# A change to a kernel

A Trainium2 kernel in raw Bass. Each change is traced through the code before it is run; then its result is given, and at the end why.

## The inputs

From the reference program:

~~~python
D_MODEL = 2048
BATCH = 1
SEQ = 256
DEPTH = 1
N_MIXERS = 2
EPS = 1e-6
ML_HEADS = 8
ML_DQK = 128
ML_DV = 256
ML_CHUNK = 64
GATE_CAP = 15.0
SW_HEADS = 32
SW_KV_HEADS = 4
SW_HEAD_DIM = 64
SW_WINDOW = 128
SW_BLOCK = 128
D_FF = 5632
CONV_WIDTH = 3
kernel_name = "hybrid_mlstm_swa_convffn_adaln"
_drawn_inputs = setup_inputs
def setup_inputs(seed: int = 0) -> dict:
    key = jax.random.key(seed)
    ks = jax.random.split(key, 24)
    D, F = D_MODEL, D_FF
    H = ML_HEADS
    ml_in = 2 * H * ML_DQK + 2 * H * ML_DV + 2 * H
    sw_in = (SW_HEADS + 2 * SW_KV_HEADS) * SW_HEAD_DIM
    def nrm(k, shape, scale):
        return jax.random.normal(k, shape, jnp.float32) * scale
    f_bias = jnp.linspace(3.0, 6.0, H, dtype=jnp.float32)
    gate_bias = jnp.concatenate([nrm(ks[4], (H,), 0.1), f_bias + nrm(ks[5], (H,), 0.1)])
    return {
        "x": nrm(ks[0], (BATCH, SEQ, D), 1.0),
        "c": nrm(ks[1], (BATCH, D), 1.0),
        "l0_w_mod": nrm(ks[2], (D, 6 * D), 0.5 * D ** -0.5),
        "l0_b_mod": nrm(ks[3], (6 * D,), 0.01),
        "l0_w_in": nrm(ks[6], (D, ml_in), D ** -0.5),
        "l0_gate_bias": gate_bias,
        "l0_h_norm": 1.0 + nrm(ks[7], (H * ML_DV,), 0.02),
        "l0_w_out": nrm(ks[8], (H * ML_DV, D), (H * ML_DV) ** -0.5),
        "l0_w_up": nrm(ks[9], (D, 2 * F), D ** -0.5),
        "l0_conv_w": nrm(ks[10], (CONV_WIDTH, 2 * F), CONV_WIDTH ** -0.5),
        "l0_conv_b": nrm(ks[11], (2 * F,), 0.01),
        "l0_w_down": nrm(ks[12], (F, D), F ** -0.5),
        "l1_w_mod": nrm(ks[13], (D, 6 * D), 0.5 * D ** -0.5),
        "l1_b_mod": nrm(ks[14], (6 * D,), 0.01),
        "l1_w_qkv": nrm(ks[15], (D, sw_in), D ** -0.5),
        "l1_q_norm": 1.0 + nrm(ks[16], (SW_HEAD_DIM,), 0.02),
        "l1_k_norm": 1.0 + nrm(ks[17], (SW_HEAD_DIM,), 0.02),
        "l1_sinks": nrm(ks[18], (SW_HEADS,), 1.0),
        "l1_w_out": nrm(ks[19], (SW_HEADS * SW_HEAD_DIM, D), (SW_HEADS * SW_HEAD_DIM) ** -0.5),
        "l1_w_up": nrm(ks[20], (D, 2 * F), D ** -0.5),
        "l1_conv_w": nrm(ks[21], (CONV_WIDTH, 2 * F), CONV_WIDTH ** -0.5),
        "l1_conv_b": nrm(ks[22], (2 * F,), 0.01),
        "l1_w_down": nrm(ks[23], (F, D), F ** -0.5),
    }
def setup_inputs(seed=0):
    import zlib
    import numpy as np
    out = dict(_drawn_inputs(seed))
    spreads = {}
    factors = {'l0_b_mod': 4.938, 'l0_h_norm': 78.974, 'l0_conv_b': 87.613}
    for name, (base, spread) in spreads.items():
        noise = np.random.default_rng([zlib.crc32(name.encode()), seed]).standard_normal(out[name].shape)
        drawn = base * np.exp(spread * noise) if base else spread * noise
        out[name] = __import__('jax').numpy.asarray(drawn.astype(out[name].dtype))
    for name, factor in factors.items():
        out[name] = (out[name] * factor).astype(out[name].dtype)
    return out
~~~

## The kernel

This version passes the check below. Parts that the changes do not touch are left out, as marked.

~~~python
import concourse.bass as bass
from concourse import mybir
from contextlib import ExitStack
def hybrid_mlstm_convffn_adaln_kernel(nc, x_d, c_d, w_mod, b_mod, w_in, gate_bias, h_norm, w_out,
                                      w_up, conv_w, conv_b, w_down, out_d):
    f32 = mybir.dt.float32
    f32r = mybir.dt.float32r
    ALU = mybir.AluOpType
    ACT = mybir.ActivationFunctionType
    ds = bass.ds
    P = 128
    SEQ, D = x_d.shape[1], x_d.shape[2]
    TB = SEQ // P
    KT = D // P
    H = gate_bias.shape[0] // 2
    DV = h_norm.shape[0] // H
    DK = (w_in.shape[1] - 2 * H * DV - 2 * H) // (2 * H)
    F = w_down.shape[0]
    FT = F // P
    COL_K, COL_V, COL_O, COL_G = H * DK, 2 * H * DK, 2 * H * DK + H * DV, 2 * H * DK + 2 * H * DV
    EPS, GATE_CAP = 1e-6, 15.0
    QUARTER = 512
# ... lines 23 to 25 left out
    assert (TB, KT, DK, DV, H) == (2, 16, 128, 256, 8) and FT == 44
    K_FIRST = 6
    PAIRS = (K_FIRST // 2, (KT - K_FIRST) // 2)
    PASS = ([("V", j) for j in range(4)] + [("O", j) for j in range(4)]
            + [("K", 0), ("K", 1), ("Q", 0), ("Q", 1)],
            [("K", 0), ("K", 1), ("Q", 0), ("Q", 1)]
            + [(kind, j) for j in range(4) for kind in "VO"])
    STRIPS = len(PASS[0])
# ... lines 34 to 40 left out
    for n in CHUNKS:
        U_UP.append(u)
        U_DOWN.append(u + 2 * n)
        u += 3 * n
    N_UNITS = u
    F_TILE = [0, 16, 32]
    OUT_ORDER = [(0, 0), (0, 1), (0, 2), (1, 0), (1, 1), (1, 2), (0, 3), (1, 3)] \
        + [(q, g) for q in (2, 3) for g in range(4)]
    PAIR0 = F_TILE
    C_SH1, C_SC1, C_G1, C_SH2, C_SC2, C_G2 = (D * n for n in range(6))
    MOD_ORDER = [C_SC1, C_SH1, C_G1, C_SC2, C_SH2, C_G2]
    M0_COLS, M1_COLS = K_FIRST * P, (KT - K_FIRST) * P
    MODS_ALONE = 2 * KT
    MOD_SLOT = [V_PASS1 + p for p in (5, 7, 8, 10, 12, 13, 15, 17, 18)] \
        + [V_VO + e for e in (0, 1, 3, 4, 6, 8, 9, 11, 13, 14, 16, 18, 19, 21, 23, 24, 26, 28, 29, 31, 33, 34,
                              36, 38)] \
        + [V_OUT + f for f in (2, 4, 5, 7, 9, 10, 12, 13, 15, 17, 19, 21, 23, 26, 28)]
    assert len(MOD_SLOT) == 3 * KT
    MOD_WIDE = 2 * KT
    WIDE_LOADS = KT // 4
# ... lines 61 to 67 stand in the diff
        KB = 1024
        BASE = (nc.sbuf_base + 63) // 64 * 64
        def place(name, shape, offset, dt=f32):
            return nc.alloc_sbuf_tensor_at(name, shape, dt, offset=BASE + offset)
        raw = place("raw", [P, 4, UNIT], 0)
        mod_raw = place("mod_raw", [P, 2, UNIT], 32 * KB)
        m0 = place("m0", [P, 8, 2 * M0_COLS], 0)
        m1 = place("m1", [P, 3, M1_COLS], 32 * KB)
        w_hi = place("w_hi", [P, 4, HALF], 48 * KB, f32r)
# ... lines 77 to 100 stand in the diff
        weights = place("weights", [P, 384], 104 * KB)
        probs = place("probs", [P, 384], 104 * KB + 1536)
# ... lines 103 to 109 stand in the diff
        neg_b = place("neg_b", [H, SEQ], 116 * KB)
        a_row = place("a_row", [H, SEQ], 117 * KB)
        neg_m = place("neg_m", [H, SEQ], 118 * KB)
        em_row = place("em_row", [H, SEQ], 119 * KB)
        y_acc = place("y_acc", [P, TB, D], 184 * KB)
        conv_gate = place("conv_gate", [P, 2, SEQ], 80 * KB)
        conv_val = place("conv_val", [P, 2, SEQ], 82 * KB)
        act_full = place("act_full", [P, 2, SEQ], 84 * KB)
        up_sum = place("up_sum", [P, 2, SEQ], 86 * KB)
        ident = place("ident", [P, P], tail)
        ones = place("ones", [P, P], tail + 512)
        mask = place("mask", [P, SEQ], tail + KB)
        wg_hi = place("wg_hi", [P, 2 * H * KT], tail + 2 * KB, f32r)
        wg_lo = place("wg_lo", [P, 2 * H * KT], tail + 3 * KB, f32r)
        wg_raw = place("wg_raw", [P, KT, 2 * H], tail + 5 * KB)
        F_ROW0 = 8 * H
        m_row = place("m_row", [H, SEQ], tail + 5 * KB)
        ones_row = place("ones_row", [H, SEQ], tail + 4 * KB)
        y_tmp = place("y_tmp", [P, TB, QUARTER], tail + 2 * KB)
        cT = place("cT", [P, KT], tail + 6144)
        hnT = place("hnT", [P, KT], tail + 6208)
# ... lines 131 to 143 stand in the diff
        wg_in = sem("wg_in")
        consts_made = sem("consts_made")
        pool_step = sem("pool_step")
        m0_in = [sem(f"m0_in{s}") for s in range(8)]
        m0_used, m0_summed = sem("m0_used"), sem("m0_summed")
        m1_in = [sem(f"m1_in{s}") for s in range(3)]
        m1_used = sem("m1_used")
        half_in = [sem(f"half_in{s}") for s in range(8)]
        raw_in = [sem(f"raw_in{s}") for s in range(4)]
        raw_done = sem("raw_done")
        w_hi_made = sem("w_hi_made")
        half_done = sem("half_done")
        evac0, seeded, evac1 = sem("evac0"), sem("seeded"), sem("evac1")
        mod_in = [sem(f"mod_in{s}") for s in range(2)]
        wide_in = [sem(f"wide_in{s}") for s in range(2)]
        mod_done = sem("mod_done")
        acc_cleared = sem("acc_cleared")
        acc_first = [sem(f"acc_first{s}") for s in range(2)]
        acc_ready = [sem(f"acc_ready{s}") for s in range(2)]
        colsum_done = sem("colsum_done")
# ... lines 164 to 166 left out
        sc_made = sem("sc_made")
        sq_made = sem("sq_made")
        ms_made = sem("ms_made")
        rstd_made = sem("rstd_made")
        xn_made = sem("xn_made")
        xT_ready = sem("xT_ready")
        xT_copied = sem("xT_copied")
        ss_summed, eps_set = sem("ss_summed"), sem("eps_set")
        y_last, z_made, diag_made, rstd_row, t_made = (sem("y_last"), sem("z_made"), sem("diag_made"),
                                                       sem("rstd_row"), sem("t_made"))
        hm_hi_made, hm_scaled, hm_made = sem("hm_hi_made"), sem("hm_scaled"), sem("hm_made")
        wg_hi_made, wg_made = sem("wg_hi_made"), sem("wg_made")
        g_ready, f_copied = sem("g_ready"), sem("f_copied")
        gb_scaled = sem("gb_scaled")
        th_made, ef_made, lf_made = sem("th_made"), sem("ef_made"), sem("lf_made")
        b_made, a_made, m_made, nm_made, em_made = (sem("b_made"), sem("a_made"), sem("m_made"),
                                                    sem("nm_made"), sem("em_made"))
        aem_ready, aem_made = sem("aem_ready"), sem("aem_made")
        g_summed = sem("g_summed")
# ... lines 186 to 192 stand in the diff
        den_step, rden_made = sem("den_step"), sem("rden_made")
        h_ss_made, h_ms_made, h_rstd_made = sem("h_ss_made"), sem("h_ms_made"), sem("h_rstd_made")
        h_scale_made = sem("h_scale_made")
        hT_ready, tanh_made, sig_made = sem("hT_ready"), sem("tanh_made"), sem("sig_made")
        gated_made, o_hi_made, o_made = sem("gated_made"), sem("o_hi_made"), sem("o_made")
        y_scaled = sem("y_scaled")
        x_added = sem("x_added")
        conv_base, tap1_made = sem("conv_base"), sem("tap1_made")
        silu_made, act_hi_made, prod_made = sem("silu_made"), sem("act_hi_made"), sem("prod_made")
        pair_done = sem("pair_done")
        out_stored = sem("out_stored")
        RAW0 = 8
        SUM_BANK = (3, 0)
        def m0_adds(i):
            return (1,) if i % 2 == 0 else (0, 1)
        def m0_added(i):
            return sum(len(m0_adds(j)) for j in range(i + 1)), sum(2 - len(m0_adds(j)) for j in range(i + 1))
        def mod_place(k):
            if MOD_WIDE <= k < 3 * KT:
                j = k - MOD_WIDE
                if j % 4 >= 2:
                    return mod_wide[:, j % 2, :], wide_in[j % 2], j // 4 + 1
                return mod_raw[:, j % 2, :], mod_in[j % 2], MOD_WIDE // 2 + j // 4 + 1
            return mod_raw[:, k % 2, :], mod_in[k % 2], k // 2 + 1 - (WIDE_LOADS if k >= 3 * KT else 0)
        def strip_of(vh):
            n = int(vh >= V_PASS1)
            m, kp = divmod(vh - n * V_PASS1, PAIRS[n])
            return n, n * STRIPS + m, n * PAIRS[0] + kp
        def strip_banks(m):
            return 4 + 2 * (m % 2)
        def strip_sums(n, m):
# ... lines 224 to 230 stand in the diff
            return ps[:, strip_banks(m) + b, :].rearrange("p (h d) -> p h d", h=2)
        def head_at(e, offset):
            h, rest = divmod(e - offset, E_HEAD)
            return h if rest == 0 and 0 <= h < H else None
        def wait_from_1(engine, semaphore, count):
            if count > 0:
                engine.wait_ge(semaphore, count)
        def mod_rows(t):
            return ds(t * P, P)
        def a_src(w, col):
            return w[:, ds(col, P)].rearrange("(k p) n -> p k n", p=P)
        def b_src(w, row, col):
            return w[ds(row, 4 * P), ds(col, QUARTER)].rearrange("(k p) n -> p k n", p=P)
        block = ctx.enter_context(nc.Block())
        @block.sync
        def _(sp):
            def load(use, src, shape_k, plus=0):
                sp.wait_ge(raw_done, plus * 2 + 2 * use + 2)
                sp.sem_inc(sp_began, 1)
# ... lines 250 to 282 left out
            def load_half(vh):
                n, m, kp = strip_of(vh)
                kind, j = PASS[n][m - n * STRIPS]
                col = STRIP_COL[kind] + QUARTER * j
# ... lines 287 to 290 left out
                sp.dma_start(raw[:, vh // 2 % 4, (vh % 2) * HALF:(vh % 2 + 1) * HALF]
                             .rearrange("p (k n) -> p k n", k=2),
                             w_in[2 * kp * P:2 * (kp + 1) * P, col:col + QUARTER]
# ... lines 294 to 316 left out
            for r in range(16):
# ... lines 318 to 324 left out
                load(U_OUT + r, b_src(w_out, 4 * P * g, QUARTER * q), 4)
# ... lines 326 to 334 left out
            def load_down_chunk(n, first):
                for q in range(first, 4):
                    for r in range(CHUNKS[n] // 4):
                        load(U_DOWN[n] + q * (CHUNKS[n] // 4) + r,
                             b_src(w_down, P * F_TILE[n] + 4 * P * r, QUARTER * q), 4)
# ... lines 340 to 358 left out
            for q in range(4):
                for t in range(TB):
                    sp.wait_ge(x_added, 2 + 2 * (4 + q) + t + 1)
                    sp.dma_start(out_d[0, t * P:(t + 1) * P, q * QUARTER:(q + 1) * QUARTER],
                                 x[:, t, q * QUARTER:(q + 1) * QUARTER]).then_inc(out_stored, 16)
            sp.wait_ge(out_stored, 16 * 4 * TB)
        @block.gpsimd
        def _(pool):
# ... lines 367 to 371 left out
            nc.gpsimd.memset(ident[:], 0.0).then_inc(pool_step, 1)
            nc.gpsimd.memset(mask[:], 0.0).then_inc(pool_step, 1)
            pool.wait_ge(pool_step, 2)
            nc.gpsimd.affine_select(out=ident[:], in_=ident[:], compare_op=ALU.not_equal, fill=1.0,
# ... lines 376 to 380 left out
            nc.gpsimd.memset(ones[:], 1.0).then_inc(consts_made, 1)
# ... lines 382 to 389 left out
            nc.gpsimd.tensor_scalar(ms, ss, 1.0 / D, EPS, ALU.mult, ALU.add).then_inc(ms_made, 1)
# ... lines 391 to 397 left out
                .then_inc(wg_in, 16)
            pool.wait_ge(wg_in, 16)
            for j in range(4):
                src = wg_raw[:, j // 2 * 8:j // 2 * 8 + 8, j % 2 * H:(j % 2 + 1) * H]
                hi = wg_hi[:, j * 8 * H:(j + 1) * 8 * H].rearrange("p (k h) -> p k h", h=H)
                lo = wg_lo[:, j * 8 * H:(j + 1) * 8 * H].rearrange("p (k h) -> p k h", h=H)
                nc.gpsimd.tensor_copy(hi, src).then_inc(wg_hi_made, 1)
                pool.wait_ge(wg_hi_made, j + 1)
                nc.gpsimd.tensor_tensor(lo, src, hi.bitcast(f32), ALU.subtract).then_inc(wg_made, 1)
            def head(h):
                pool.wait_ge(h_ss_made, 2 * h + 2)
                nc.gpsimd.tensor_scalar(h_ms, h_ss, 1.0 / DV, EPS, ALU.mult, ALU.add)\
                         .then_inc(h_ms_made, 1)
                pool.wait_ge(h_ms_made, h + 1)
                nc.gpsimd.tensor_tensor(h_rstd, h_ms, minus_half, ALU.pow)\
                         .then_inc(h_rstd_made, 1)
                pool.wait_ge(h_rstd_made, h + 1)
                wait_from_1(pool, gated_made, 2 * h)
                nc.gpsimd.tensor_tensor(h_scale, h_rstd, rden, ALU.mult).then_inc(h_scale_made, 1)
# ... lines 417 to 424 stand in the diff
            clear_acc(4)
            for h in range(5, H):
                head(h)
            def add_y(i):
                for t in range(TB):
                    pool.wait_ge(y_scaled, 4 + 2 * i + t + 1)
                    part = x[:, t, ds(i * QUARTER, QUARTER)]
                    nc.gpsimd.tensor_tensor(part, part, y_tmp[:, t, :], ALU.add).then_inc(x_added, 1)
            for t in range(TB):
                pool.wait_ge(x_in[t], 32)
            nc.gpsimd.memset(ss_quarter[:, :, 4], EPS).then_inc(eps_set, 1)
            with pool.Fori(0, 3) as i:
                add_y(i)
            pool.wait_ge(colsum_done, 5)
            clear_acc(5)
            pool.wait_ge(ss_summed, 1)
            nc.gpsimd.tensor_tensor(rstd, ms, minus_half, ALU.pow).then_inc(rstd_made, 1)
            for n, tiles in enumerate(CHUNKS):
                with pool.Fori(0, tiles // 2) as i:
                    for k in range(2):
# ... lines 445 to 448 left out
                        nc.gpsimd.tensor_tensor(act_full[:, k, :], conv_gate[:, k, :],
                                                conv_val[:, k, :], ALU.mult).then_inc(prod_made, 1)
# ... lines 451 to 456 left out
        def _(act):
# ... lines 458 to 581 left out
            def copy_g_bc(b, count, bank):
                act.wait_ge(g_summed, count)
                nc.scalar.activation(g_bc[:, b * QUARTER:(b + 1) * QUARTER], ps[:, bank, :],
                                     ACT.Copy).then_inc(g_copied, 1)
            def attend(e):
# ... lines 587 to 607 left out
                if e == 4:
                    act.wait_ge(aem_ready, 1)
                    nc.scalar.activation(a_em[:].rearrange("p a h -> p (a h)"), ps[:, 0, 0:4 * H],
                                         ACT.Copy).then_inc(aem_made, 1)
                h = head_at(e, E_PV + 2)
                if h is not None:
                    act.wait_ge(evac1, 2 * (4 + 2 * (h // 2) + 2))
                    wait_from_1(act, gated_made, 2 * h)
                    nc.scalar.activation(o_sig[:], o_acc[:, h, :, :], ACT.Tanh, scale=0.5)\
                             .then_inc(tanh_made, 1)
                h = head_at(e, E_SCORES + 1)
                if h is not None:
                    act.wait_ge(gaps_made, 2 * h + 2)
                    nc.scalar.activation(weights[:], weights[:], ACT.Exp, scale=-1.0)\
                             .then_inc(exp_made, 1)
                h = head_at(e, E_PV + 1)
                if h is not None:
                    act.wait_ge(rden_made, h + 1)
                    wait_from_1(act, h_scale_made, h)
                    for t in range(TB):
                        nc.scalar.activation(h_junk[:, t, :], ps[:, 2 + t, 0:DV], ACT.Square,
                                             scale=rden[:, t:t + 1], accum_out=h_ss[:, t:t + 1])\
                                 .then_inc(h_ss_made, 1)
                h = head_at(e, E_HT + 1)
                if h is not None:
                    act.wait_ge(hT_ready, h + 1)
                    for j in range(2):
                        nc.scalar.activation(o_hi[:, (2 * h + j) * SEQ:(2 * h + j + 1) * SEQ],
# ... lines 636 to 643 stand in the diff
                if (p - V_VO) % PAIRS[1] == 0:
                    take_strip(STRIPS + 4 + (p - V_VO) // PAIRS[1] - 1)
                attend(p - V_VO)
            def squares(q, t):
                act.wait_ge(x_added, 2 + 2 * q + t + 1)
                if q:
                    act.wait_ge(sq_made, TB + 2 * (q - 1) + t + 1)
                nc.scalar.activation(sq_junk[:, t * QUARTER:(t + 1) * QUARTER],
                                     x[:, t, q * QUARTER:(q + 1) * QUARTER], ACT.Square,
                                     scale=float(D) ** -0.5, accum_out=ss_quarter[:, t, q:q + 1])\
                         .then_inc(sq_made, 1)
            def take_z(q):
                act.wait_ge(xT_ready, KT // 2 + q + 1)
                if q == 2:
                    act.wait_ge(mod_done, 2 + 3 * KT)
                for j in range(4):
                    k = 4 * q + j
                    nc.scalar.activation(xnT[:, k, :],
                                         ps[:, 2 + j // 2, (j % 2) * SEQ:(j % 2 + 1) * SEQ],
                                         ACT.Copy, scale=scale_p[:, k:k + 1]).then_inc(z_made, 1)
            for f in range(33):
# ... lines 665 to 677 left out
                if f in (17, 19, 27):
                    for t in range(TB):
                        squares((17, 19, 27).index(f), t)
                if f in (20, 23, 29):
                    take_z((20, 23, 29).index(f))
# ... lines 683 to 690 left out
            def take_y(n, q):
                if n:
                    act.wait_ge(y_seeded, 2 * (4 * (n - 1) + q) + 2)
                for t in range(TB):
                    nc.scalar.activation(y_acc[:, t, q * QUARTER:(q + 1) * QUARTER],
                                         ps[:, 2 * (q % 2) + t, :], ACT.Copy).then_inc(y_taken, 1)
            def seed_y(n, q):
# ... lines 698 to 702 left out
                for t in range(TB):
                    nc.scalar.activation(ps[:, 2 * (q % 2) + t, :],
                                         y_acc[:, t, q * QUARTER:(q + 1) * QUARTER], ACT.Copy)\
# ... lines 706 to 752 left out
        def _(dve):
# ... lines 754 to 761 left out
            def add_mod(m, tile, plus=0):
# ... lines 763 to 768 left out
                nc.vector.scalar_tensor_tensor(out=part, in0=src,
                                               scalar=cT[:, ds(tile, 1)], in1=part,
                                               op0=ALU.mult, op1=ALU.add).then_inc(mod_done, 1)
# ... lines 772 to 775 left out
            def add_m0(i):
# ... lines 777 to 781 left out
                for j in m0_adds(i):
                    wait_from_1(dve, m0_used, m0_added(i - 1)[0] + m0_adds(i).index(j))
                    nc.vector.scalar_tensor_tensor(out=part, in0=m0[:, i % 8, j * M0_COLS:(j + 1) * M0_COLS],
                                                   scalar=cT[:, rt + j:rt + j + 1], in1=part,
                                                   op0=ALU.mult, op1=ALU.add).then_inc(m0_used, 1)
            def add_m1(i):
# ... lines 788 to 791 left out
                nc.vector.scalar_tensor_tensor(out=part, in0=m1[:, i % 3, :],
                                               scalar=cT[:, i % KT:i % KT + 1], in1=part,
                                               op0=ALU.mult, op1=ALU.add).then_inc(m1_used, 1)
            def modulate_lo(n, first, last):
                for k in range(first, last):
                    dve.wait_ge(hm_hi_made, n * KT + k + 1)
                    nc.vector.tensor_scalar(xnT[:, k, :], xnT[:, k, :], scale_p[:, k:k + 1],
                                            shift_p[:, k:k + 1], ALU.mult, ALU.add)\
# ... lines 800 to 807 left out
            nc.vector.tensor_scalar(gate_b15, gate_b, 1.0 / GATE_CAP, None, ALU.mult)\
# ... lines 809 to 830 left out
            for p in range(V_PASS1, V_VO):
                split_lo(p + 3)
                k = K_FIRST + 4 + 2 * (p - V_PASS1)
                if k < KT:
                    modulate_lo(0, k, k + 2)
                add_due_mods(p)
            def attend(e):
                if e == 1:
                    dve.wait_ge(lf_made, 1)
                    dve.wait_ge(consts_made, 5)
                    nc.vector.tensor_tensor_scan(neg_b[:], ones_row[:], neg_lf[:], 0.0, ALU.mult,
                                                 ALU.add).then_inc(b_made, 1)
                    dve.wait_ge(b_made, 1)
                    nc.vector.scalar_tensor_tensor(out=a_row[:], in0=th_i[:], scalar=GATE_CAP,
                                                   in1=neg_b[:], op0=ALU.mult, op1=ALU.add)\
                             .then_inc(a_made, 1)
                    dve.wait_ge(a_made, 1)
                    nc.vector.tensor_tensor_scan(m_row[:], a_row[:], a_row[:], 0.0, ALU.max, ALU.max)\
                             .then_inc(m_made, 1)
# ... lines 850 to 876 stand in the diff
                                                   op0=ALU.mult, op1=ALU.mult).then_inc(probs_made, 1)
                h = head_at(e, E_PV + 1)
                if h is not None:
                    dve.wait_ge(pv_done, h + 1)
                    den = ps[:, 2:4, DV]
                    nc.vector.tensor_scalar(neg_den, den, -1.0, None, ALU.mult).then_inc(den_step, 1)
                    dve.wait_ge(den_step, 3 * h + 1)
                    nc.vector.tensor_tensor(den_abs, neg_den, den, ALU.max).then_inc(den_step, 1)
                    dve.wait_ge(den_step, 3 * h + 2)
                    nc.vector.tensor_tensor(den_max, den_abs, a_em[:, 2:4, h], ALU.max)\
                             .then_inc(den_step, 1)
                    dve.wait_ge(den_step, 3 * h + 3)
                    nc.vector.reciprocal(rden, den_max).then_inc(rden_made, 1)
                h = head_at(e, E_PV + 3)
                if h is not None:
                    dve.wait_ge(h_scale_made, h + 1)
                    dve.wait_ge(sig_made, h + 1)
                    wait_from_1(dve, hT_ready, h)
                    for t in range(TB):
                        nc.vector.scalar_tensor_tensor(out=gated[:, t, :], in0=ps[:, 2 + t, 0:DV],
                                                       scalar=h_scale[:, t:t + 1], in1=o_sig[:, t, :],
                                                       op0=ALU.mult, op1=ALU.mult)\
                                 .then_inc(gated_made, 1)
                h = head_at(e, E_HT + 1)
                if h is not None:
                    dve.wait_ge(o_hi_made, 2 * h + 2)
                    for j in range(2):
                        k = 2 * h + j
                        nc.vector.scalar_tensor_tensor(out=o_lo[:, k * SEQ:(k + 1) * SEQ],
                                                       in0=ps[:, 0, j * SEQ:(j + 1) * SEQ],
                                                       scalar=hnT[:, k:k + 1],
                                                       in1=o_hi[:, k * SEQ:(k + 1) * SEQ].bitcast(f32),
                                                       op0=ALU.mult, op1=ALU.subtract)\
                                 .then_inc(o_made, 1)
# ... lines 911 to 914 left out
            def scale_y(yq, unit_end):
                bank = 4 + 2 * (yq % 2)
                dve.wait_ge(half_done, 2 * unit_end + 2)
                dve.wait_ge(g_copied, 4)
                for t in range(TB):
                    dve.wait_ge(x_added, 2 * yq + t + 1)
                    nc.vector.tensor_tensor(y_tmp[:, t, :], ps[:, bank + t, :],
                                            g_bc[:, yq * QUARTER:(yq + 1) * QUARTER], ALU.mult)\
                             .then_inc(y_scaled, 1)
            def finish(q):
                part = slice(q * QUARTER, (q + 1) * QUARTER)
                dve.wait_ge(g_copied, 8)
                for t in range(TB):
# ... lines 928 to 934 left out
                    nc.vector.tensor_tensor(y_tmp[:, t, :], ps[:, 2 * (q % 2) + t, :], g_bc[:, part],
                                            ALU.mult).then_inc(y_scaled, 1)
# ... lines 937 to 939 left out
            for f in range(31):
                split_lo(V_OUT + f + 3)
                attend(V_OUT + f - V_VO)
                if f in (14, 16, 24):
                    q = (14, 16, 24).index(f)
                    scale_y(q, U_OUT + f // 2 - 1)
                add_due_mods(V_OUT + f)
            last = slice(3 * QUARTER, 4 * QUARTER)
            for t in range(TB):
# ... lines 949 to 953 left out
                nc.vector.tensor_tensor(y_tmp[:, t, :], ps[:, 6 + t, :], g_bc[:, last], ALU.mult)\
# ... lines 955 to 963 left out
            for t in range(TB):
                nc.vector.tensor_scalar(rstd_diag[:, t, :], ident[:], rstd[:, t:t + 1], None, ALU.mult)\
                         .then_inc(diag_made, 1)
            def normalise(k):
                dve.wait_ge(z_made, k + 1)
                nc.vector.tensor_tensor(xnT[:, k, :], xnT[:, k, :], ps[:, 0, 0:SEQ], ALU.mult)\
# ... lines 970 to 984 left out
            def add_g2(tile, plus):
# ... lines 986 to 988 left out
                nc.vector.scalar_tensor_tensor(out=acc[:, 1, :], in0=mod_raw[:, 0, :],
                                               scalar=cT[:, ds(tile + plus, 1)], in1=acc[:, 1, :],
                                               op0=ALU.mult, op1=ALU.add).then_inc(mod_done, 1)
            for n, tiles in enumerate(CHUNKS):
                with dve.Fori(0, tiles // 2) as i:
                    for r in range(4):
# ... lines 995 to 997 left out
                        buf = (conv_val if r % 2 else conv_gate)[:, k, :]
# ... lines 999 to 1008 left out
                        nc.vector.scalar_tensor_tensor(out=buf[:, 1:SEQ], in0=total[:, 0:SEQ - 1],
                                                       scalar=cvT[:, ds(col + 2 * FT, 1)],
                                                       in1=buf[:, 1:SEQ], op0=ALU.mult, op1=ALU.add)\
                                 .then_inc(tap1_made, 1)
                        dve.wait_ge(tap1_made, 4 * i + w + 1)
                        nc.vector.scalar_tensor_tensor(out=buf[:, 2:SEQ], in0=total[:, 0:SEQ - 2],
                                                       scalar=cvT[:, ds(col, 1)],
                                                       in1=buf[:, 2:SEQ], op0=ALU.mult, op1=ALU.add)\
                                 .then_inc(conv_done, 1)
                        if r % 2:
                            dve.wait_ge(silu_made, 2 * i + pair + 1)
                            dve.wait_ge(conv_done, 4 * i + w + 1)
                            nc.vector.tensor_tensor(act_hi[:, ds((2 * i + k) * SEQ, SEQ)],
                                                    conv_gate[:, k, :], conv_val[:, k, :], ALU.mult)\
# ... lines 1023 to 1032 left out
        def _(pe):
            mm = nc.tensor.matmul
            def up_k_tile(w, v, k):
# ... lines 1036 to 1038 left out
                mm(ps[:, 4 + w % 4, :], hi, both, start=(k == 0), stop=False, skip_group_check=True)
                return mm(ps[:, 4 + w % 4, 0:SEQ], lo, hm_hi[:, k, :], start=False, stop=(k == KT - 1),
# ... lines 1041 to 1050 left out
            def b_half(u, half, banks, group, groups, act_hi3, act_lo3, clear=True):
                v = 2 * u + half
                pe.wait_ge(raw_done, RAW0 + v + 1)
                for j in range(2):
                    k = 4 * group + 2 * half + j
                    first, final = k == 0 and clear, k == 4 * groups - 1
                    hi = w_hi[:, v % 4, j * QUARTER:(j + 1) * QUARTER]
                    lo = w_lo[:, v % 4, j * QUARTER:(j + 1) * QUARTER]
                    for t in range(TB):
# ... lines 1060 to 1062 left out
                        mm(out, s_hi, hi, start=first, stop=False, skip_group_check=True)
                        mm(out, s_hi, lo, start=False, stop=False, skip_group_check=True)
                        last = mm(out, s_lo, hi, start=False, stop=final, skip_group_check=True)
                last.then_inc(half_done, 1)
            def last_unit(u, banks, k0, act_hi3, act_lo3):
                pe.wait_ge(raw_done, RAW0 + 2 * u + 2)
                for t in range(TB):
                    out = ps[:, banks + t, :]
                    for j in range(4):
                        v, c0 = 2 * u + j // 2, (j % 2) * QUARTER
                        hi, lo = w_hi[:, v % 4, c0:c0 + QUARTER], w_lo[:, v % 4, c0:c0 + QUARTER]
                        s_hi = act_hi3[:, k0 + j, t * P:(t + 1) * P]
                        s_lo = act_lo3[:, k0 + j, t * P:(t + 1) * P]
                        mm(out, s_hi, hi, start=False, stop=False, skip_group_check=True)
                        mm(out, s_hi, lo, start=False, stop=False, skip_group_check=True)
                        last = mm(out, s_lo, hi, start=False, stop=(j == 3), skip_group_check=True)
# ... lines 1079 to 1082 left out
            def in_half(vh):
                n, m, kp = strip_of(vh)
                kind = PASS[n][m - n * STRIPS][0]
# ... lines 1086 to 1095 left out
                for i in range(2):
                    k = 2 * kp + i
                    if kind in "VO":
                        hi = w_hi[:, vh % 4, i * QUARTER:(i + 1) * QUARTER]
                        lo = w_lo[:, vh % 4, i * QUARTER:(i + 1) * QUARTER]
                        for t in range(TB):
# ... lines 1102 to 1104 left out
                            mm(out, s_hi, hi, start=(k == 0), stop=False, skip_group_check=True)
                            mm(out, s_hi, lo, start=False, stop=False, skip_group_check=True)
                            last = mm(out, s_lo, hi, start=False, stop=(k == final),
                                      skip_group_check=True)
                    else:
                        for f in range(4):
                            c0 = i * QUARTER + f * P
                            out = ps[:, bank + f // 2, (f % 2) * SEQ:(f % 2 + 1) * SEQ]
                            hi, lo = w_hi[:, vh % 4, c0:c0 + P], w_lo[:, vh % 4, c0:c0 + P]
                            mm(out, hi, hm_hi[:, k, :], start=(k == 0 and f % 2 == 0), stop=False,
                               skip_group_check=True)
                            mm(out, hi, hm_lo[:, k, :], start=False, stop=False, skip_group_check=True)
                            last = mm(out, lo, hm_hi[:, k, :], start=False, stop=(k == final),
                                      skip_group_check=True)
                last.then_inc(half_done, 1)
            def column_sums(n, bank, first, last_k, start=True):
                for k in range(first, last_k):
                    last = mm(ps[:, bank, k:k + 1], acc[:, n % 2, k * P:(k + 1) * P],
                              ones[:, 0:1], start=start, stop=True, skip_group_check=not start)
                last.then_inc(colsum_done, 1)
            def gate_row(n, b, bank):
                mm(ps[:, bank, :], ones[:], acc[:, n % 2, b * QUARTER:(b + 1) * QUARTER],
                   start=True, stop=True).then_inc(g_summed, 1)
            def transpose_x0():
                pe.wait_ge(xn_made, TB)
                for g in range(KT // 2):
                    wait_from_1(pe, xT_copied, g - 3)
                    for j in range(2):
                        for t in range(TB):
                            k = 2 * g + j
                            last = nc.tensor.transpose(
                                ps[:, 4 + g % 4, j * SEQ + t * P:j * SEQ + (t + 1) * P],
                                xn0[:, t, k * P:(k + 1) * P], ident[:])
# ... lines 1138 to 1140 left out
            nc.tensor.transpose(ps[:, 0, 0:KT], c_rows[:], ident[0:KT, 0:KT]).then_inc(params_T, 1)
            pe.wait_ge(hn_in, 16)
            nc.tensor.transpose(ps[:, 1, 0:KT], hn_rows[:], ident[0:KT, 0:KT]).then_inc(params_T, 1)
            pe.wait_ge(cv_in, 32)
            for j in range(4):
                last = nc.tensor.transpose(ps[:, 2, j * 2 * FT:(j + 1) * 2 * FT], cv_rows[:, j, :],
                                           ident[0:2 * FT, 0:2 * FT])
            last.then_inc(params_T, 1)
            def sum_m0(i):
                n, rt = i // 8, 2 * (i % 8)
                pe.wait_ge(m0_in[i % 8], 16 * (n + 1))
                for k in range(K_FIRST):
                    last = mm(ps[:, SUM_BANK[n], k:k + 1], m0[:, i % 8, k * P:(k + 1) * P],
# ... lines 1154 to 1177 left out
            pe.wait_ge(hm_made, KT)
            pe.wait_ge(params_made, 3)
            out = ps[0:F_ROW0 + H, 2, 0:SEQ]
            for k in range(KT):
                c0 = k // 8 * 2 * F_ROW0 + k % 8 * H
                hi, lo = wg_hi[:, c0:c0 + F_ROW0 + H], wg_lo[:, c0:c0 + F_ROW0 + H]
                mm(out, hi, hm_hi[:, k, :], start=(k == 0), stop=False)
                mm(out, hi, hm_lo[:, k, :], start=False, stop=False)
                last = mm(out, lo, hm_hi[:, k, :], start=False, stop=(k == KT - 1))
            last.then_inc(g_ready, 1)
            def attend(e):
                if e == 3:
                    pe.wait_ge(em_made, 1)
                    pe.wait_ge(a_made, 1)
                    for j, row in ((0, a_row), (1, em_row)):
                        for t in range(TB):
                            c0 = (2 * j + t) * H
                            last = mm(ps[:, 0, c0:c0 + H], row[:, t * P:(t + 1) * P], ident[0:H, 0:H],
                                      start=True, stop=True)
                    last.then_inc(aem_ready, 1)
# ... lines 1198 to 1204 stand in the diff
                                                       gated[:, t, j * P:(j + 1) * P], ident[:])
                    last.then_inc(hT_ready, 1)
                h = head_at(e, E_PV)
                if h is not None:
# ... lines 1209 to 1238 stand in the diff
            for p in range(V_VO, V_OUT):
                in_half(p)
                attend(p - V_VO)
            o_hi3 = o_hi[:].rearrange("p (k t) -> p k t", k=KT)
            o_lo3 = o_lo[:].rearrange("p (k t) -> p k t", k=KT)
            def transpose_quarter(q):
                pe.wait_ge(x_added, 2 + 2 * q + 2)
                if q:
                    pe.wait_ge(z_made, 4 * q)
                else:
                    pe.wait_ge(gated_made, 2 * H)
                for j in range(4):
                    k = 4 * q + j
                    for t in range(TB):
                        c0 = (j % 2) * SEQ + t * P
                        last = nc.tensor.transpose(ps[:, 2 + j // 2, c0:c0 + P],
                                                   x[:, t, k * P:(k + 1) * P], ident[:])
                last.then_inc(xT_ready, 1)
            for r in range(16):
# ... lines 1258 to 1263 left out
                pe.wait_ge(o_made, 4 * g + 4)
# ... lines 1265 to 1267 left out
                for half in range(2):
                    b_half(U_OUT + r, half, 4 + 2 * (q % 2), g, 4, o_hi3, o_lo3)
                    attend(V_OUT + 2 * r + half - V_VO)
                    if 2 * r + half in (18, 21, 27):
                        transpose_quarter((18, 21, 27).index(2 * r + half))
                if r == 5:
                    pe.wait_ge(mod_done, 2 + 2 * KT)
                    pe.wait_ge(g_copied, 4)
# ... lines 1276 to 1280 left out
            pe.wait_ge(o_made, 2 * H)
            for t in range(TB):
                last = mm(ps[:, 0, t * P:(t + 1) * P], ones[:], rstd_diag[:, t, :], start=True, stop=True)
# ... lines 1284 to 1328 left out
def kernel(**inputs):
# ... lines 1330 to 1335 left out
    for name in _INS:
        a = _np.ascontiguousarray(inputs[name])
        arrays[f"in_{name}_dram"] = a
        args.append(nc.dram_tensor(f"in_{name}_dram", a.shape, _mybir.dt.from_np(a.dtype),
                                   kind="ExternalInput").ap())
    shape = inputs["x"].shape
    args.append(nc.dram_tensor("out_0_dram", shape, _mybir.dt.float32, kind="ExternalOutput").ap())
# ... lines 1343 to 1345 left out
~~~

## The check

Each version is built for the chip and then run in the instruction-level simulator with its race detector on. The run must end, and the outputs must be finite and agree with the reference within bounds. A version can fail by a data race, a semaphore race, a deadlock, NaN or inf, wrong values, a read of memory that it has not written, or a refusal by the build. The simulator fills memory that was never written with NaN and refuses most reads of bytes that still belong to an earlier tile.

## Change 1, to the kernel above

~~~diff
--- before.py
+++ after.py
@@ -61,7 +61,7 @@
     MOD_LOAD = [V_PASS1 + 5, V_PASS1 + 6] + [max(V_PASS1 + 6, p + 11) for p in MOD_SLOT[:MOD_WIDE]] \
         + [V_OUT + 11, V_OUT + 11] + [max(V_OUT + 11, p + 11) for p in MOD_SLOT[MOD_WIDE:-4]]
     E_SCORES, E_PV, E_HT, E_HEAD = 5, 9, 13, 5
-    E_GATE = 18
+    E_GATE, GATE_HEADS = (18, 23, 33, 43), (3, 4, 6, 8)
     with ExitStack() as ctx:
         def sem(name):
             return ctx.enter_context(nc.semaphore(name))
@@ -77,24 +77,26 @@
         w_lo = place("w_lo", [P, 4, HALF], 64 * KB, f32r)
         acc = place("acc", [P, 2, D], 80 * KB)
         g_bc = place("g_bc", [P, D], 96 * KB)
+        m_bc = place("m_bc", [P, H, SEQ], 96 * KB)
         x = place("x", [P, TB, D], 104 * KB)
         hm = place("hm", [P, KT, 2, SEQ], 120 * KB, f32r)
         hm_hi, hm_lo = hm[:, :, 0, :], hm[:, :, 1, :]
         hm_full = place("hm_full", [P, KT, 2, SEQ], 120 * KB)
         xnT = hm_full[:, :, 1, :]
         mod_wide = place("mod_wide", [P, 2, D], 136 * KB)
-        v = place("v", [P, H, TB, DV], 152 * KB)
+        V_END = 152 * KB + 4 * H * TB * (DV + 1)
+        v = place("v", [P, H, TB, DV + 1], 152 * KB)
         o_lo = place("o_lo", [P, KT * SEQ], 152 * KB, f32r)
         act_lo = place("act_lo", [P, 16 * SEQ], 152 * KB, f32r)
-        o_acc = place("o_acc", [P, H, TB, DV], 168 * KB)
-        o_hi = place("o_hi", [P, KT * SEQ], 168 * KB, f32r)
+        o_acc = place("o_acc", [P, H, TB, DV], V_END)
+        o_hi = place("o_hi", [P, KT * SEQ], V_END, f32r)
         act_hi = place("act_hi", [P, 16 * SEQ], 168 * KB, f32r)
         xn0 = place("xn0", [P, TB, D], 168 * KB)
-        kq = place("kq", [P, 2 * H, SEQ], 184 * KB)
-        sq_junk = place("sq_junk", [P, TB * QUARTER], 184 * KB)
+        kq = place("kq", [P, 2 * H, SEQ], V_END + 16 * KB)
+        sq_junk = place("sq_junk", [P, TB * QUARTER], 185 * KB)
         ss_quarter = place("ss_quarter", [P, TB, 5], 192 * KB)
         rstd_diag = place("rstd_diag", [P, TB, P], 193 * KB)
-        tail = 200 * KB
+        tail = V_END + 32 * KB
         c_rows = place("c_rows", [KT, P], 96 * KB)
         hn_rows = place("hn_rows", [KT, P], 96 * KB + 512)
         cv_rows = place("cv_rows", [2 * FT, 4, P], 97 * KB)
@@ -103,7 +105,7 @@
         gated = place("gated", [P, TB, DV], 107 * KB)
         o_sig = place("o_sig", [P, TB, DV], 109 * KB)
         h_junk = place("h_junk", [P, TB, DV], 113 * KB)
-        m_sel = place("m_sel", [H, SEQ], 112 * KB)
+        a_em = place("a_em", [P, 4, H], 111 * KB)
         f_row = place("f_row", [H, SEQ], 113 * KB)
         th_i = place("th_i", [H, SEQ], 114 * KB)
         neg_lf = place("neg_lf", [H, SEQ], 115 * KB)
@@ -131,13 +133,13 @@
         cvT = place("cvT", [P, 4 * 2 * FT], tail + 6272)
         scale_p = place("scale_p", [P, KT], tail + 7680)
         shift_p = place("shift_p", [P, KT], tail + 7744)
-        a_em = place("a_em", [P, 4, H], tail + 7808)
-        small = place("small", [P, 14, TB], tail + 7936)
+        small = place("small", [P, 14, TB], tail + 7808)
         (ss, ms, rstd, neg_den, den_abs, den_max, rden, h_ss, h_ms, h_rstd, minus_half) = (
             small[:, n, :] for n in range(11))
         gate_b, gate_b15 = small[0:H, 11, :], small[0:H, 12, :]
         h_scale = small[:, 13, :]
         ps = ctx.enter_context(nc.psum_tensor("ps", [P, 8, 512], f32))
+        m_rows_d = nc.dram_tensor("m_rows", [H, SEQ], f32, kind="Internal").ap()
         c_in, hn_in, cv_in, gb_in = sem("c_in"), sem("hn_in"), sem("cv_in"), sem("gb_in")
         sp_began = sem("sp_began")
         x_in = [sem(f"x_in{t}") for t in range(TB)]
@@ -186,7 +188,7 @@
         g_copied = sem("g_copied")
         low_taken, up_made, conv_done = sem("low_taken"), sem("up_made"), sem("conv_done")
         y_taken, y_seeded = sem("y_taken"), sem("y_seeded")
-        m_sel_made = sem("m_sel_made")
+        m_out, m_bc_in, v_ones = sem("m_out"), sem("m_bc_in"), sem("v_ones")
         scores_made = sem("scores_made")
         gaps_made = sem("gaps_made")
         exp_made, probs_made, pv_done = sem("exp_made"), sem("probs_made"), sem("pv_done")
@@ -224,7 +226,7 @@
             kind, j = PASS[n][m - n * STRIPS]
             if kind in "VO":
                 buf = v if kind == "V" else o_acc
-                return [buf[:, 2 * j:2 * j + 2, t, :] for t in range(TB)]
+                return [buf[:, 2 * j:2 * j + 2, t, 0:DV] for t in range(TB)]
             f = (H if kind == "Q" else 0) + 4 * j
             return [kq[:, f + 2 * b:f + 2 * b + 2, :] for b in range(2)]
         def bank_pair(m, b):
@@ -417,8 +419,14 @@
                 pool.wait_ge(tanh_made, h + 1)
                 nc.gpsimd.tensor_scalar(o_sig[:], o_sig[:], 0.5, 0.5, ALU.mult, ALU.add)\
                          .then_inc(sig_made, 1)
+            nc.gpsimd.memset(v[:, :, :, DV], 1.0).then_inc(v_ones, 1)
             pool.wait_ge(g_ready, 1)
             nc.gpsimd.memset(ones_row[:], 1.0).then_inc(consts_made, 1)
+            pool.wait_ge(m_made, 1)
+            pool.dma_start(m_rows_d[:, :], m_row[:]).then_inc(m_out, 16)
+            pool.wait_ge(m_out, 16)
+            pool.dma_start(m_bc[:].rearrange("p h t -> p (h t)"),
+                           m_rows_d.rearrange("h t -> (h t)").partition_broadcast(P)).then_inc(m_bc_in, 16)
             for h in range(5):
                 head(h)
             pool.wait_ge(g_summed, 4)
@@ -636,8 +644,9 @@
                                              ps[:, 0, j * SEQ:(j + 1) * SEQ], ACT.Copy,
                                              scale=hnT[:, 2 * h + j:2 * h + j + 1])\
                                  .then_inc(o_hi_made, 1)
-                b, rest = divmod(e - E_GATE - 1, E_HEAD)
-                if rest == 0 and 0 <= b < 4:
+                if e - 1 in E_GATE:
+                    b = E_GATE.index(e - 1)
+                    act.wait_ge(gaps_made, 4 * b + 4)
                     copy_g_bc(b, b + 1, 1)
             for p in range(V_VO, V_OUT):
                 slot_hi(p)
@@ -850,27 +859,24 @@
                     dve.wait_ge(m_made, 1)
                     nc.vector.tensor_tensor(neg_m[:], neg_b[:], m_row[:], ALU.subtract)\
                              .then_inc(nm_made, 1)
-                h = head_at(e, E_SCORES - 1)
-                if h is not None:
-                    wait_from_1(dve, scores_made, h)
-                    nc.vector.tensor_scalar(m_sel[:], m_row[:], ident[0:H, h:h + 1], None, ALU.mult)\
-                             .then_inc(m_sel_made, 1)
                 h = head_at(e, E_SCORES + 1)
                 if h is not None:
                     if h == 0:
                         dve.wait_ge(aem_made, 1)
-                    dve.wait_ge(scores_made, h + 1)
-                    nc.vector.scalar_tensor_tensor(out=weights[:, 0:SEQ], in0=ps[:, 0, 0:SEQ],
+                        dve.wait_ge(m_bc_in, 16)
+                    wait_from_1(dve, probs_made, h)
+                    nc.vector.scalar_tensor_tensor(out=weights[:, 0:SEQ], in0=m_bc[:, h, :],
                                                    scalar=a_em[:, 0, h:h + 1], in1=mask[:, 0:SEQ],
                                                    op0=ALU.subtract, op1=ALU.max)\
                              .then_inc(gaps_made, 1)
-                    nc.vector.scalar_tensor_tensor(out=weights[:, SEQ:SEQ + P], in0=ps[:, 0, P:SEQ],
+                    nc.vector.scalar_tensor_tensor(out=weights[:, SEQ:SEQ + P], in0=m_bc[:, h, P:SEQ],
                                                    scalar=a_em[:, 1, h:h + 1], in1=mask[:, 0:P],
                                                    op0=ALU.subtract, op1=ALU.max)\
                              .then_inc(gaps_made, 1)
                 h = head_at(e, E_SCORES + 2)
                 if h is not None:
                     dve.wait_ge(exp_made, h + 1)
+                    dve.wait_ge(scores_made, h + 1)
                     wait_from_1(dve, pv_done, h)
                     nc.vector.scalar_tensor_tensor(out=probs[:], in0=ps[:, 1, 0:SEQ + P],
                                                    scalar=float(DK) ** -0.5, in1=weights[:],
@@ -1198,7 +1204,10 @@
                 h = head_at(e, E_HT)
                 if h is not None:
                     pe.wait_ge(gated_made, 2 * h + 2)
-                    pe.wait_ge(gaps_made, 2 * min(h + 2, H))
+                    if h == 0:
+                        pe.wait_ge(aem_made, 1)
+                    else:
+                        pe.wait_ge(o_made, 2 * h)
                     for j in range(2):
                         for t in range(TB):
                             last = nc.tensor.transpose(ps[:, 0, j * SEQ + t * P:j * SEQ + (t + 1) * P],
@@ -1209,30 +1218,24 @@
                     pe.wait_ge(probs_made, h + 1)
                     pe.wait_ge(evac1, 2 * (4 + 2 * (h // 2) + 1))
                     wait_from_1(pe, gated_made, 2 * h)
-                    mm(ps[:, 2, 0:DV], probs[:, 0:P], v[:, h, 0, :], start=True, stop=True)
-                    mm(ps[:, 2, DV:DV + 1], probs[:, 0:P], ones[:, 0:1], start=True, stop=True)
-                    mm(ps[:, 3, 0:DV], probs[:, P:SEQ], v[:, h, 0, :], start=True, stop=False)
-                    mm(ps[:, 3, 0:DV], probs[:, SEQ:SEQ + P], v[:, h, 1, :], start=False, stop=True)
-                    mm(ps[:, 3, DV:DV + 1], probs[:, P:SEQ], ones[:, 0:1], start=True, stop=False)
-                    mm(ps[:, 3, DV:DV + 1], probs[:, SEQ:SEQ + P], ones[:, 0:1], start=False, stop=True)\
+                    if h == 0:
+                        pe.wait_ge(v_ones, 1)
+                    mm(ps[:, 2, 0:DV + 1], probs[:, 0:P], v[:, h, 0, :], start=True, stop=True)
+                    mm(ps[:, 3, 0:DV + 1], probs[:, P:SEQ], v[:, h, 0, :], start=True, stop=False)
+                    mm(ps[:, 3, 0:DV + 1], probs[:, SEQ:SEQ + P], v[:, h, 1, :], start=False, stop=True)\
                         .then_inc(pv_done, 1)
-                b, rest = divmod(e - E_GATE, E_HEAD)
-                if rest == 0 and 0 <= b < 4:
+                if e in E_GATE:
+                    b = E_GATE.index(e)
                     pe.wait_ge(mod_done, 2 + KT)
-                    pe.wait_ge(probs_made, b + 3)
+                    pe.wait_ge(probs_made, GATE_HEADS[b])
                     gate_row(2, b, 1)
                 h = head_at(e, E_SCORES)
                 if h is not None:
-                    pe.wait_ge(m_sel_made, h + 1)
                     if h == 0:
                         pe.wait_ge(evac1, 8)
-                        pe.wait_ge(aem_made, 1)
-                    if h >= 2:
-                        pe.wait_ge(o_made, 2 * (h - 1))
                     wait_from_1(pe, probs_made, h)
-                    if 3 <= h <= 6:
-                        pe.wait_ge(g_copied, h - 2)
-                    mm(ps[:, 0, 0:SEQ], ones[0:H, :], m_sel[:], start=True, stop=True)
+                    if h in GATE_HEADS:
+                        pe.wait_ge(g_copied, GATE_HEADS.index(h) + 1)
                     mm(ps[:, 1, 0:SEQ], kq[:, h, 0:P], kq[:, H + h, :], start=True, stop=True)
                     mm(ps[:, 1, SEQ:SEQ + P], kq[:, h, P:SEQ], kq[:, H + h, P:SEQ], start=True, stop=True)\
                         .then_inc(scores_made, 1)
~~~

### Trace

1. Hunks in order.
 - E_GATE becomes e = 18, 23, 33, 43 with GATE_HEADS 3, 4, 6, 8 (was 18 and a step of 5).
 - m_bc is added at 96 KB; v rows widen to 257; o_acc, o_hi, kq and tail move by 64 bytes; sq_junk moves to 185 KB.
 - a_em moves to 111 KB; small moves; m_sel goes.
 - A DRAM tensor m_rows is added, with semaphores m_out, m_bc_in and v_ones; m_sel_made goes.
 - Strip destinations become `0:DV`.
 - Pool: a ones memset into v and two DMAs.
 - ACT: the g_bc copy follows the E_GATE tuple and waits on gaps_made.
 - DVE: the gaps read m_bc, not PSUM bank 0; the scores wait moves to the probs step.
 - PE: new waits before the hT transposes; PV takes the denominator from the ones column; gate rows and scores are rewaited.

2. Space. v takes 4·8·2·257 = 16448 bytes, so V_END is 168 KB + 64. o_acc ends at 184 KB + 64, kq at 200 KB + 64, which equals tail. small ends at tail + 7808 + 112 = 200 KB + 7984; before it ended at 200 KB + 8048. The total shrinks by 64 bytes.

3. Does o_lo destroy v that is still needed? o_lo of head h covers bytes 2048h to 2048h+2047 from 152 KB. v of head h starts at 2056h, so for h = 7 the ranges start at 14336 and 14392. Only v of heads up to h is hit. o_lo waits o_hi_made, which follows hT_ready, gated_made and pv_done of head h. This closes. o_hi and o_acc share V_END with 2048 bytes a head each, as a pair.

4. Does sq_junk at 185 KB collide? o_hi ends at 184 KB + 64, so it clears it. kq is last read by scores of head 7 at e = 5+35 = 40, and squares start at f = 17, which is e = 57, behind x_added.

5. m_bc against g_bc. Each g_bc quarter is 2 KB and covers m_bc heads 2b and 2b+1. The copy does `act.wait_ge(gaps_made, 4 * b + 4)`, which means both gaps of heads 0 to 2b+1. For b = 0 that is 4, for b = 3 it is 16. Closed. Before that, m_bc is filled by a DMA behind m_out 16 and read behind `dve.wait_ge(m_bc_in, 16)`.

6. Bank 1. Gate 0 at e = 18 waits probs_made 3 (heads 0 to 2; probs of head 2 at e = 17). Scores of head 3 at e = 20 wait g_copied 1. Gate 1 waits 4, scores 4 wait g_copied 2. Gate 2 at e = 33 waits 6, scores 6 at e = 35 wait g_copied 3. Gate 3 at e = 43 waits probs_made 8. The bank is handed over cleanly.

7. Bank 0. Transposes of head 0 wait aem_made; those of head h wait `o_made, 2 * h`, after ACT's o_hi read of the previous head, since o_lo waits o_hi_made. Closed. PV writes 257 columns of one bank, under 512, and its operands have matching widths.

8. Ones memset. The last element, v[:,7,1,256], sits at byte 16444 from 152 KB, which is word 15 of xn0 at 168 KB. xn0[:,0,0:128] is read by the first transpose. Is the memset ordered after that read? Pool reaches it after the wg split, whose printed waits are wg_in and wg_hi_made; neither is shown by the printed lines to follow the transposes. Lines 391 to 397 are left out and could hold a wait, so this stays a possible race, not a settled one.

9. Who else waits on the moved gate rows? g_summed is raised once by each gate_row. Pool runs `for h in range(5): head(h)`, then `pool.wait_ge(g_summed, 4)`, `clear_acc(4)`, and only then `for h in range(5, H): head(h)`. So heads 5, 6 and 7 on Pool start after gate row 3. In the old code gate rows ran at e = 18, 23, 28, 33, so g_summed reached 4 at e = 33. Now the fourth is at e = 43.

10. What does PE need before e = 43? Head 5: PV at e = 9+25 = 34, transposes at E_HT = 13+25 = 38 with `pe.wait_ge(gated_made, 2 * h + 2)`, which is 12. DVE makes gated of head 5 at e = 37 behind `dve.wait_ge(h_scale_made, h + 1)`, which is 6. The sixth h_scale_made comes from Pool's head(5), which stands behind g_summed 4. By e = 38 PE has issued gates 0, 1 and 2 only, so g_summed is 3.

11. Can anything break the cycle? PE's attend calls run in e order on one queue, so e = 43 (f = 3 of the output loop) cannot pass the wait at e = 38. The other gate_row uses for the second gate come later still. Head 6's PV at e = 39 also needs gated_made 12. Pool's own queue is one program, with head(5) textually after the wait. The loop is PE e = 38 → DVE gated 5 → Pool head(5) → g_summed 4 → PE e = 43.

12. Weighing. The cycle in steps 9 to 11 rests on printed lines, holds on every schedule, and comes before any output store. The possible xn0 overlap would be met earlier in time but depends on left-out lines. The forecast is that PE, DVE and Pool stop for ever at head 5: a deadlock.

Verdict before the run: it deadlocks (chance of passing: 3 in 100).

### Result

The version deadlocked.

~~~text
DeadlockException: Deadlock detected!
simulate(): machine quiescent with 11 timeline(s) still parked — deadlock:
  Core 0: DVE waits for PL, PL waits for PE, PE waits for DVE.
  The program has branches, so an instruction said to be still to come may never run.
  Core 0: DVE is stuck at I-3397 (EventSemaphore, just before kernel.py:902): h_scale_made (Sem208) is 5 and must be >= 6. PL I-1055 (TensorTensor, kernel.py:418) would add 1, but comes 5 instructions after I-1046, where PL is stuck; 2 more instructions would add to it.
  Core 0: PL is stuck at I-1046 (Memset, kernel.py:386): g_summed (Sem188) is 3 and must be >= 4. PE I-6389 (Matmult, kernel.py:1132) would add 1, but comes 79 instructions after I-6299, where PE is stuck; 4 more instructions would add to it.
  Core 0: PE is stuck at I-6299 (EventSemaphore, just before kernel.py:1213): gated_made (Sem212) is 10 and must be >= 12. DVE I-3398 (TensorScalarPtr, kernel.py:902) would add 1, but comes 1 instruction after I-3397, where DVE is stuc
~~~

## Trying a fix

Steps 9 to 11 found this ring: DVE at h_scale_made 5 of 6, Pool at g_summed 3 of 4, PE at gated_made 10 of 12. A repair lets Pool run heads 5 and 6 first, yet not head 7. The MOD_SLOT entry V_VO + 38 likely needs that clear too, so it moves behind e = 42.

~~~diff
--- before.py
+++ after.py
@@ -54,6 +54,6 @@
     MOD_SLOT = [V_PASS1 + p for p in (5, 7, 8, 10, 12, 13, 15, 17, 18)] \
         + [V_VO + e for e in (0, 1, 3, 4, 6, 8, 9, 11, 13, 14, 16, 18, 19, 21, 23, 24, 26, 28, 29, 31, 33, 34,
-                              36, 38)] \
-        + [V_OUT + f for f in (2, 4, 5, 7, 9, 10, 12, 13, 15, 17, 19, 21, 23, 26, 28)]
+                              36)] \
+        + [V_OUT + f for f in (2, 3, 4, 5, 7, 9, 10, 12, 13, 15, 17, 19, 21, 23, 26, 28)]
     assert len(MOD_SLOT) == 3 * KT
     MOD_WIDE = 2 * KT
@@ -428,9 +428,9 @@
             pool.dma_start(m_bc[:].rearrange("p h t -> p (h t)"),
                            m_rows_d.rearrange("h t -> (h t)").partition_broadcast(P)).then_inc(m_bc_in, 16)
-            for h in range(5):
+            for h in range(H - 1):
                 head(h)
             pool.wait_ge(g_summed, 4)
             clear_acc(4)
-            for h in range(5, H):
+            for h in range(H - 1, H):
                 head(h)
             def add_y(i):
~~~

PE at e = 43 needs gated_made 14 and probs_made 8, both made by DVE at e = 42 before its modulation step, and Pool's head(6) no longer waits for the gate. Head 7, due at e = 45, stays behind the clear. MOD_SLOT keeps 48 entries without repeats; two load positions in MOD_LOAD move to V_OUT + 13 and V_OUT + 14. The left-out modulation and load lines, and the xn0 overlap of step 8, are the risks. A pass is likely. Chance of passing: 82 in 100.

The patched version passed the check.

The run confirms the patched version as a whole under the check; it was not run on a chip. It cures the fault: Pool's `head(5)` and `head(6)` no longer stand behind `pool.wait_ge(g_summed, 4)`, and every gate row stays where the change put it. The `MOD_SLOT` move is a guess at left-out lines, not tested alone. The patch takes the modulation slot at e = 38 away and adds one at e = 43, and `clear_acc(4)` now also follows heads 5 and 6.

## Why change 1 failed

A wait in a program holds back everything queued behind it. When the step that raises its semaphore moves later, nothing queued there may be needed by the raising engine before the new position.

The same Pool wait stands in the passing kernel. Its fourth gate row at 18 + 15 = 33 protected it, since PE ran it before the head 5 transposes.

Each engine runs its own instruction stream, and the Trainium skill's page on hangs lists an unsatisfiable set of semaphore waits as a cause, so a chip would hang too.

The trace in hindsight. The forecast was right, by the real cause. Steps 9 to 11 decided it, and they hold.

Step 8 rested on left-out lines. The ones memset does overlap word 15 of `xn0`. The patch changes neither that memset nor the addresses, and the patched version passed with the race detector on, so the checker finds no race there. Which line orders it is not printed, and for a chip this settles nothing.

To carry over. When a step of a software pipeline is moved later on one engine, list every wait on its semaphore in the other engines' program order, and check that nothing queued behind such a wait is needed by the moving engine before the new position.
